# A change to a kernel

A Trainium2 kernel in Tile. Each change is traced through the code before it is run; then its result is given, and at the end why.

## The inputs

From the reference program:

~~~python
D_MODEL = 1024
BATCH = 1
SEQ = 1024
DEPTH = 1
N_GROUPS = 4
GROUP_W = D_MODEL // N_GROUPS
MIX_W = N_GROUPS * GROUP_W
HEADS = 4
HEAD_DIM = GROUP_W // HEADS
Q_BLOCK = 128
EPS = 1e-6
NSA_KV_DIM = HEAD_DIM
CMP_LEN = 32
CMP_STRIDE = 16
CMP_HIDDEN = 256
SLC_BLOCK = 64
SLC_TOPK = 16
WINDOW = 512
N_NSA_BRANCH = 3
DIFF_QK_DIM = HEAD_DIM // 2
DIFF_V_DIM = HEAD_DIM
RET_CHUNK = 128
SSM_HEAD_DIM = HEAD_DIM
SSM_HEADS = GROUP_W // SSM_HEAD_DIM
SSM_GROUPS = 2
SSM_STATE = 128
CONV_W = 4
CONV_CH = GROUP_W + 2 * SSM_GROUPS * SSM_STATE
SSM_CHUNK = 128
N_ALIBI_HEADS = 2 * HEADS
IN_W = sum(w for _, w in IN_LAYOUT)
kernel_name = "hymba_nsa_diff_retnet_ssd_trunk"
_first_inputs = setup_inputs
_narrow_inputs = setup_inputs
~~~

## The kernel

This version passes the check below. Parts that the changes do not touch are left out, as marked.

~~~python
import math
from contextlib import ExitStack
import ml_dtypes
import numpy as np
import concourse.bass as bass
import concourse.tile as tile
from concourse import mybir
from concourse._compat import with_exitstack
F32 = mybir.dt.float32
F32R = mybir.dt.float32r
BF16 = mybir.dt.bfloat16
AF = mybir.ActivationFunctionType
ALU = mybir.AluOpType
AX = mybir.AxisListType.X
PSUM = bass.MemoryType.PSUM
NOSYNC = mybir.DependencyInfo(mybir.DependencyClass.NoSync, mybir.DependencyReason.DATA)
S = 1024
D = 1024
P = 128
NT = S // P
HT = NT // 2
NK = D // P
EPS = 1e-6
LAM_INIT = 0.8 - 0.6 * math.exp(-0.3 * 0)
NEG = -3.0e38
WINDOW = 512
PRIO = 400
W_FIRST = {1: (0, 1), 3: (2, 3)}
X_GROUPS = ((0, 1), (2, 3), (4, 5), (6, 7))
R_DIFF, R_NSA = 2, 1
W_ATT, W_REC, W_PROJ = 420, 80, 660
LAG = 4
LEAD = 4
FIN = 1
X_CUT = 1
AHEAD = 3
FREE = 8
LO_POOL = 4
NSA_SLOPES = [2.0 ** (-(2 * i + 1)) for i in range(4)]
DIFF_SLOPES = [2.0 ** (-(2 * i + 2)) for i in range(4)]
OFF = {}
_o = 0
for _n, _w in (("nsa_q", 256), ("k_cmp", 64), ("v_cmp", 64), ("k_slc", 64), ("v_slc", 64),
               ("k_win", 64), ("v_win", 64), ("gate", 12), ("nsa_z", 256), ("diff_q", 256),
               ("diff_k", 256), ("diff_v", 256), ("diff_z", 256), ("ret_q", 256), ("ret_k", 256),
               ("ret_v", 256), ("ret_z", 256), ("ssm_z", 256), ("xbc", 768), ("dt", 4)):
    OFF[_n] = _o
    _o += _w
def shape_constants():
# ... lines 50 to 83 left out
def merge(*streams):
    live = [[g, 1.0 / n, 0.0] for g, n in streams]
    while live:
        waiting = []
        for s in sorted(live, key=lambda e: e[2]):
# ... lines 89 to 97 left out
            break
        else:
            raise RuntimeError("streams wait for each other")
def run(g):
    for _ in g:
        pass
def chain(*gens):
    for g in gens:
        yield from g
@with_exitstack
def hybrid_trunk_kernel(ctx: ExitStack, tc: tile.TileContext, a, out, dbg=None):
    nc = tc.nc
    V, A, T, G, SP = nc.vector, nc.scalar, nc.tensor, nc.gpsimd, nc.sync
    pool = ctx.enter_context(tc.tile_pool(name="sb", bufs=1))
    psum = ctx.enter_context(tc.tile_pool(name="ps", bufs=1, space=PSUM))
    dram = ctx.enter_context(tc.tile_pool(name="dr", bufs=1, space=bass.MemoryType.DRAM))
    RINGS = dict(wraw=(1, 4352), whi=(2, 4352), wlo=(2, 4352), ev=(3, 2048), e=(4, 2048), pth=(3, 2048),
                 ptl=(3, 2048), t=(8, 1024), u=(4, 1024), sm=(8, 32), sj=(2, 576), ch=(3, 1536), ce=(3, 1024))
    SLOTS = dict(h=16, b=15)
    rings = {n: pool.ring(b * sz, name="r_" + n) for n, (b, sz) in RINGS.items()}
    slots = {n: [pool.ring(4096, name=f"s_{n}{i}") for i in range(c)]
             for n, c in SLOTS.items()}
    held = {}
    wpieces = []
    uid = [0]
    def sb(tag, shape, dt=F32):
        uid[0] += 1
        name = f"{tag}{uid[0]}"
        if tag == "w":
            return wpieces.pop(0)
        if tag in rings:
            return rings[tag].tile(shape, dt, name=name, padded_shape=[P] + list(shape[1:]))
        assert slots[tag], tag + " has no free slot"
        s = slots[tag].pop(0)
        t = s.tile(shape, dt, name=name)
        held[t.tensor.name] = (tag, s)
        return t
    def free(*tiles):
        for t in tiles:
            tag, s = held.pop(t.tensor.name)
            slots[tag].append(s)
    def const(name, shape, dt=F32):
        return pool.tile(shape, dt, name=name, tag=name, bufs=1)
    PSB = dict(S=3, O=1, mm=2, R=2)
    PMAP = dict(S='S', PT='R', O='O', mm='mm', R='R')
    def ps(tag, shape):
        uid[0] += 1
        return psum.tile(shape, F32, name=f"{tag}{uid[0]}", tag=PMAP[tag], bufs=PSB[PMAP[tag]])
    pace = []
    def scores(tile_, *args, **kw):
        ins = T.matmul(tile_, *args, **kw)
        if kw["start"]:
            pace.append(ins)
    def paced(ins):
        if len(pace) > AHEAD + FREE:
            tc.add_manual_dep(ins.ins, pace[-1 - AHEAD].ins.name, NOSYNC, reason="pace")
    def bc(ap, n):
        return ap[:, :, None].to_broadcast([ap.shape[0], ap.shape[1], n])
    x = a["x"][0]
    xt = [sb("b", [P, D]) for _ in range(NT)]
    for c in range(X_CUT):
        cs = slice(c * D // X_CUT, (c + 1) * D // X_CUT)
# ... lines 160 to 162 left out
    ident, tri_le = tri[:, 0, :], tri[:, 1, :]
    nrow = sb("t", [NK, P])
    SP.dma_start(nrow, a["norm_w"][0].rearrange("(r c) -> r c", c=P))
    FIRST = [(OFF["diff_v"], 256), (OFF["gate"], 12), (OFF["dt"], 4)]
    w_raw = {}
    def load_first(q):
        w_raw[q], o = sb("b", [P, 2, 272]), 0
        for off, n in FIRST:
            SP.dma_start(w_raw[q][:, :, o:o + n],
                         a["w_in"][0].rearrange("(k p) c -> p k c", p=P)[:, 2 * q:2 * q + 2, off:off + n])
            o += n
# ... lines 174 to 186 left out
    mhalf = const("mhalf", [P, 32])
    G.memset(mhalf, -0.5)
    def rsqrt_mean(dst, ssq, n):
        V.tensor_scalar(dst, ssq, 1.0 / n, EPS, op0=ALU.mult, op1=ALU.add)
        G.tensor_tensor(dst, dst, mhalf[:, :dst.shape[-1]], op=ALU.pow)
# ... lines 192 to 211 left out
    def proj_t(cols, evac):
        w = weights(w_in, cols)
        for u in range(2):
# ... lines 215 to 223 left out
            yield
    def proj_n(cols, evac, w=None, step=True):
        c = sum(n for _, n in cols)
        w = w or weights(w_in, cols)
        for t in range(NT):
            hs = slice(t * P, (t + 1) * P)
            p = ps("mm", [P, c])
            for k in range(NK):
                paced(T.matmul(p, h_hi[k][:, hs], w[k][0], start=(k == 0), stop=False))
                T.matmul(p, h_hi[k][:, hs], w[k][1], start=False, stop=False)
                T.matmul(p, h_lo[k][:, hs], w[k][0], start=False, stop=(k == NK - 1))
                if step and k % 2 and k < NK - 1:
                    yield
            evac(t, p)
            yield
    def split(hi, lo, src, scale=1.0):
        A.activation(hi, src, AF.Copy, scale=scale)
        if scale == 1.0:
            V.tensor_tensor(lo, src, hi.bitcast(F32), op=ALU.subtract)
        else:
            V.scalar_tensor_tensor(lo, src, scale, hi.bitcast(F32), op0=ALU.mult, op1=ALU.subtract)
    def move(dst, src):
        SP.dma_start(dst.bitcast(F32), src.bitcast(F32))
    gates = const("gates", [P, NT, 12])
    dtraw = const("dtraw", [P, NT, 4])
    d_vd = dram.tile([P, 4, NT, P], F32R, name="d_vd")
    def evac_n1(t, p):
        st = sb("ev", [P, 4, P], F32R)
        pv = p[:, 0:256].rearrange("p (h d) -> p h d", h=4)
        split(st[:, :, 0:64], st[:, :, 64:128], pv)
        move(d_vd[:, :, t, :], st)
        V.tensor_copy(gates[:, t, :], p[:, 256:268])
        V.tensor_copy(dtraw[:, t, :], p[:, 268:272])
# ... lines 257 to 264 left out
            ss = sb("sm", [P, 2])
# ... lines 266 to 312 left out
    NVEC = [("nsa_pe_k", 16), ("nsa_pe_v", 16), ("ssm_conv_w", 24), ("ssm_conv_b", 6),
# ... lines 314 to 317 left out
        src = a[n][0]
# ... lines 319 to 334 left out
    V.tensor_copy(vec, pv[:, :nvec])
    def vcol(name, i):
        return vec[:, vofs[name] + i:vofs[name] + i + 1]
    d_kaug = dram.tile([3, 8, S], F32R, name="d_kaug")
    d_qaug = dram.tile([8, 8, S], F32R, name="d_qaug")
# ... lines 340 to 344 left out
    def stack_store(name, n):
        return dram.tile([2, n, S], F32R, name=name)
    d_dq, d_dk, d_nq = (stack_store("d_" + n, 256) for n in ("dq", "dk", "nq"))
    d_nk = stack_store("d_nk", P)
    def evac_split(store, j, scale=1.0):
        def f(u, p):
            hi, lo = sb("ev", [P, 512], F32R), sb("ev", [P, 512], F32R)
            split(hi, lo, p, scale)
            for i, e in enumerate((hi, lo)):
                move(store[i, j * P:(j + 1) * P, u * 512:u * 512 + 512], e)
        return f
# ... lines 356 to 368 left out
    def ln_small(y, d, w):
        V.tensor_copy(w[0], d.bitcast(mybir.dt.int32))
        V.tensor_scalar(w[0], w[0], math.log(2.0) / 2 ** 23, -(127 - 0.043) * math.log(2.0), op0=ALU.mult, op1=ALU.add)
        A.activation(w[1], w[0], AF.Exp, scale=-1.0)
        V.tensor_tensor(w[1], w[1], d, op=ALU.mult)
        V.tensor_scalar(w[2], w[1], 1.0, None, op0=ALU.add)
        V.reciprocal(w[2], w[2])
        V.scalar_tensor_tensor(w[1], w[1], -1.0, w[2], op0=ALU.add, op1=ALU.mult)
        V.tensor_tensor(w[2], w[1], w[1], op=ALU.mult)
        V.tensor_scalar(w[2], w[2], 2.0 / 3, 2.0, op0=ALU.mult, op1=ALU.add)
        V.tensor_tensor(w[1], w[1], w[2], op=ALU.mult)
        V.tensor_tensor(y, w[0], w[1], op=ALU.add)
    class Stats:
        def __init__(self, nb, u):
            self.nb, self.nc = nb, u + 1
            w = nb * HT
            self.t = sb("sj", [P, 144])
            self.nm = self.t[:, 0:self.nc * w].rearrange("p (b i c) -> p b i c", i=HT, c=self.nc)
            self.d = self.t[:, 2 * w:(2 + self.nc) * w].rearrange("p (b i c) -> p b i c", i=HT, c=self.nc)
            self.w = [self.t[:, (4 + j) * w:(5 + j) * w] for j in range(8)]
            if u:
                V.memset(self.t[:, 0:2 * w], -NEG)
                V.memset(self.t[:, 2 * w:4 * w], 0.0)
        def tile(self, s, b, i, c, bound=None):
            i %= HT
            nm = self.nm[:, b, i, c:c + 1]
            if bound is None:
                V.tensor_reduce(nm, s, axis=AX, op=ALU.max, negate=True)
            else:
                V.tensor_tensor_reduce(s, s, bound, -1.0, -NEG, ALU.add, ALU.min, nm)
            A.activation(s, s, AF.Exp, bias=nm, scale=1.0 if bound is None else -1.0,
                         accum_out=self.d[:, b, i, c:c + 1])
# ... lines 401 to 431 left out
        def rows(self, d_sh):
            n = self.nb * HT
            p = ps("PT", [P, P])
            T.transpose(p[:2 * n, :], self.t[:, 0:2 * n], ident)
            sh = sb("t", [P, P], F32R)
            A.activation(sh[:2 * n, :], p[:2 * n, :], AF.Copy)
            move(d_sh.rearrange("r (i c) -> (r i) c", c=P), sh[:2 * n, :])
    def diag_bound(w):
        return bounds[:, 640 - w:640]
    def pair(m):
        return m[:, None, :].to_broadcast([P, 2, P])
    consts_r = {}
    def const_r(name, shape):
        if name not in consts_r:
            consts_r[name] = const(name, shape, F32R)
        return consts_r[name]
    y_diff = {}
    d_sd = [[dram.tile([4, S // 2], F32R, name="d_sd%d%d" % (h, u)) for u in range(2)] for h in range(4)]
    d_sn = [[dram.tile([6, S // 2], F32R, name="d_sn%d%d" % (h, u)) for u in range(2)] for h in range(4)]
    def diff_rows(h, u):
# ... lines 452 to 455 left out
        st = Stats(2, u)
        for i in range(HT * u, HT * u + HT):
            n = (i + 1) * P
            for c0 in range(0, n, 512):
                c1 = min(n, c0 + 512)
                if c1 - c0 <= 256:
                    s = ps("S", [P, 2, 256])
# ... lines 463 to 465 left out
                    for m in range(2):
                        st.tile(s[:, m, :c1 - c0], m, i, c0 // 512, diag_bound(c1 - c0))
                    yield
                    continue
                for m in range(2):
                    s = ps("S", [P, 512])
                    scores(s[:, :max(256, c1 - c0)], qa[h, m][0:100, i * P:n], ka[h, m][0:100, c0:max(c1, c0 + 256)],
                             start=True, stop=True)
                    st.tile(s[:, :c1 - c0], m, i, c0 // 512, diag_bound(c1 - c0) if c1 == n else None)
                    yield
        st.shifts()
        for _ in range(LAG):
            yield
        st.rows(d_sd[h][u])
        for m in range(2):
            move(qa[h, m][98:100, 512 * u:512 * u + 512], d_sd[h][u][2 * m:2 * m + 2, :])
        yield
    def score_t(s, w, parts, mask_lo, mask_hi):
        last = len(parts) - 1
        masks = [m for m in (mask_lo, mask_hi) if m is not None]
        for n, (k, q) in enumerate(parts):
            scores(s[:k.shape[-1], :q.shape[-1]], k, q, start=(n == 0), stop=(n == last and not masks))
        for n, (c, mk_) in enumerate(masks):
            kk = parts[0][0].shape[-1]
            T.matmul(s[:kk, c:c + mk_.shape[-1]], ident_bf[:kk, :kk], mk_, start=False, stop=(n == len(masks) - 1))
    def pv(o, e, vv, c0, w, first, last, hi_eng):
        kk = e.shape[0]
        hi, lo = sb("pth", [P, 512], F32R), sb("ptl", [P, 512], F32R)
        if hi_eng is A:
            A.activation(hi[:kk, :w], e, AF.Copy)
        else:
            G.tensor_scalar(hi[:kk, :w], e, 1.0, 1.0, op0=ALU.mult, op1=ALU.mult)
        V.tensor_tensor(lo[:kk, :w], e, hi[:kk, :w].bitcast(F32), op=ALU.subtract)
        T.matmul(o[:, c0:c0 + w], vv, hi[:kk, :w], start=first, stop=False)
        T.matmul(o[:, c0:c0 + w], vv, lo[:kk, :w], start=False, stop=last)
    def halves(dst, o):
        A.activation(dst, o[64:128, :], AF.Copy)
        V.tensor_tensor(dst, o[0:64, :], dst, op=ALU.add)
    def wide(q, lo, hi):
        a = min(lo, hi - 256)
        return q[:, a:hi], lo - a
    def diff_out(h, u):
# ... lines 508 to 512 left out
        for kb in range(nk):
# ... lines 514 to 516 left out
            if w <= 256:
                s = ps("S", [P, 2, 256])
# ... lines 519 to 524 left out
                es = [e[:, 0, :w], e[:, 1, :w]]
            for m in range(2 if w > 256 else 0):
                s = ps("S", [P, 512])
                q, x0 = wide(qa[h, m][0:100], lo, hi)
                score_t(s, w, [(ka[h, m][0:100, kb * P:kb * P + P], q)],
                        (x0, m_causal_t) if kb * P >= 512 * u else None, None)
                e = sb("e", [P, 512])
                A.activation(e[:, :w], s[:, x0:x0 + w], AF.Exp)
                es.append(e[:, :w])
            V.scalar_tensor_tensor(es[0], es[1], neglam, es[0], op0=ALU.mult, op1=ALU.add)
            pv(o, es[0], vd[h][:, kb, :], lo - 512 * u, w, kb == 0, kb == nk - 1, A)
            yield
        halves(y_diff[j][64 * h2:64 * h2 + 64, 512 * u:512 * u + 512], o)
        yield
        if u:
            free(qa[h, 0], qa[h, 1], ka[h, 0], ka[h, 1], vd[h])
        if h2:
            diff_finish(j, u)
            yield
    d_ret = dram.tile([S, 256], F32, name="d_ret")
    d_ssm = dram.tile([S, 256], F32, name="d_ssm")
    def diff_finish(j, u):
        y = y_diff[j][:, u * 512:u * 512 + 512]
        p = ps("R", [P, 8, 64])
        pf = p.rearrange("p a d -> p (a d)")
        for t in range(4):
            T.transpose(pf[:, t * P:t * P + P], y[:, t * P:t * P + P], ident)
        sq, st = sb("e", [P, 8, 64]), sb("sm", [P, 8])
        A.activation(sq, p, AF.Square)
        V.tensor_reduce(st, sq, axis=AX, op=ALU.add)
        rsqrt_mean(st, st, 64)
        V.tensor_tensor(sq, p, bc(st, 64), op=ALU.mult)
        sf = sq.rearrange("p a d -> p (a d)")
        p2 = ps("R", [P, 512])
        for t in range(4):
            T.transpose(p2[:, t * P:t * P + P], sf[:, t * P:t * P + P], ident)
        A.activation(y, p2, AF.Copy)
    dtt = const("dtt", [P, 3, 32])
    lng = const("lng", [P, 12, NT])
    ex = const("ex", [P, 3, 32])
    ncs = const("ncs", [P, 64])
    d_cs = dram.tile([2, 32, P], F32, name="d_cs")
    hst = const("hst", [P, 2, P])
    cwh = const("cwh", [P, 30])
    def ssd_prep():
# ... lines 570 to 576 left out
        def hb(ap):
            return ap[:, None, :].to_broadcast([P, NT, 4])
        def v3(ap):
            return ap.rearrange("p (c h) -> p c h", h=4)
        V.tensor_tensor(v3(u[:, 0:32]), dtraw, hb(b[:, 0:4]), op=ALU.add)
        V.tensor_scalar(u[:, 32:128].rearrange("p (g t) -> p t g", t=NT), gates, -1.0, None, op0=ALU.mult)
        V.scalar_tensor_tensor(w, u, -1.0, u, op0=ALU.mult, op1=ALU.max)
        A.activation(e, w, AF.Exp, scale=-1.0)
        V.tensor_scalar(w, e, 2.0, None, op0=ALU.add)
        V.reciprocal(r, w)
        V.tensor_tensor(s, e, r, op=ALU.mult)
        V.tensor_tensor(s2, s, s, op=ALU.mult)
# ... lines 589 to 591 left out
        V.scalar_tensor_tensor(acc, acc, 1.0, s, op0=ALU.add, op1=ALU.mult)
        V.tensor_scalar(w, u, 0.0, None, op0=ALU.max)
        V.scalar_tensor_tensor(sp, acc, 2.0, w, op0=ALU.mult, op1=ALU.add)
        V.tensor_copy(dt, sp[:, 0:32])
        V.tensor_scalar(lng, sp[:, 32:128].rearrange("p (g t) -> p g t", t=NT), -1.0, None, op0=ALU.mult)
        free(big)
        V.tensor_tensor(v3(da), v3(dt), hb(b[:, 4:8]), op=ALU.mult)
        p = ps("R", [P, 32])
        T.matmul(p, ones, da, start=True, stop=True)
        dhl, c4, tot, cst = sb("t", [P, 64]), sb("t", [P, 32]), sb("t", [P, 96]), sb("t", [P, P])
        V.tensor_scalar(c4, p, 4.0, None, op0=ALU.mult)
        V.tensor_tensor(dhl[:, 0:32], da, c4, op=ALU.add)
        V.tensor_tensor(dhl[:, 0:32], dhl[:, 0:32], c4, op=ALU.subtract)
        V.tensor_tensor(dhl[:, 32:64], da, dhl[:, 0:32], op=ALU.subtract)
        pc = ps("R", [P, 256])
        T.matmul(pc[:, 0:64], tri_le, dhl, start=True, stop=True)
# ... lines 608 to 621 left out
    d_conv = dram.tile([6, P, S], F32, name="d_conv")
    def evac_conv(i):
        tl = const("tl%d" % i, [P, 3])
        def f(u, p):
            acc = sb("ev", [P, 512])
            A.activation(acc, p, AF.Identity, bias=cwh[:, 24 + i:25 + i], scale=cwh[:, 18 + i:19 + i])
            for w in range(3):
                d = 3 - w
                cw = cwh[:, 6 * w + i:6 * w + i + 1]
                V.scalar_tensor_tensor(acc[:, d:], p[:, :512 - d], cw, acc[:, d:], op0=ALU.mult, op1=ALU.add)
                if u:
                    V.scalar_tensor_tensor(acc[:, :d], tl[:, w:3], cw, acc[:, :d], op0=ALU.mult, op1=ALU.add)
            if u == 0:
                V.tensor_copy(tl, p[:, 509:512])
            th = sb("ev", [P, 512])
            A.activation(th, acc, AF.Tanh)
            V.scalar_tensor_tensor(acc, th, 1.0, acc, op0=ALU.add, op1=ALU.mult)
            SP.dma_start(d_conv[i, :, u * 512:u * 512 + 512], acc)
        return f
    def ssd_group(g):
        dt, da, dd = dtt[:, 0, :], dtt[:, 1, :], dtt[:, 2, :]
        for c in range(NT):
            cs = slice(c * P, (c + 1) * P)
            hc = slice(c * 4 + 2 * g, c * 4 + 2 * g + 2)
            ch = sb("ch", [P, 3, P])
            SP.dma_start(ch, d_conv[g:6:2, :, cs].rearrange("a p c -> p a c"))
            xT, bT, cT = ch[:, 0, :], ch[:, 1, :], ch[:, 2, :]
            p1 = ps("R", [P, 384])
            T.transpose(p1[:, 0:128], xT, ident)
            T.transpose(p1[:, 128:256], bT, ident)
            T.matmul(p1[:, 256:384], bT, cT, start=True, stop=True)
            xb = sb("t", [P, 3, P])
            A.activation(xb, p1.rearrange("p (a c) -> p a c", a=3), AF.Copy)
            xn = xb[:, 0, :].rearrange("p (h d) -> p h d", h=2)
            xs = sb("t", [P, 2, 2, 64])
            G.tensor_tensor(xs[:, 0], xn, bc(dt[:, hc], 64), op=ALU.mult)
            G.tensor_tensor(xs[:, 1], xn, bc(dd[:, hc], 64), op=ALU.mult)
            seg, csl = sb("t", [P, 2, P]), sb("t", [P, 2, P])
            SP.dma_start(seg, d_cs[0:1, hc, :].to_broadcast([P, 2, P]))
            SP.dma_start(csl, d_cs[1:2, hc, :].to_broadcast([P, 2, P]))
            G.tensor_tensor(csl, csl, pair(m_causal_t), op=ALU.add)
            for h in range(2):
                k = c * 4 + 2 * g + h
                V.scalar_tensor_tensor(seg[:, h, :], seg[:, h, :], ncs[:, k:k + 1], csl[:, h, :], op0=ALU.add,
                                       op1=ALU.add)
                A.activation(seg[:, h, :], seg[:, h, :], AF.Exp, bias=ncs[:, 32 + k:33 + k], scale=1.0)
            V.tensor_tensor(seg, xb[:, 2:3, :].to_broadcast([P, 2, P]), seg, op=ALU.mult)
            p3 = ps("R", [P, 384])
            T.matmul(p3[:, 128:256], cT, hst[:, g, :], start=True, stop=True)
            T.matmul(p3[:, 256:384], xb[:, 1, :], xs[:, 1], start=True, stop=True)
            for h in range(2):
                T.matmul(p3[:, h * 64:h * 64 + 64], seg[:, h, :], xs[:, 0, h, :], start=True, stop=True)
            hv = hst[:, g, :].rearrange("p (h d) -> p h d", h=2)
            G.tensor_tensor(hv, hv, bc(ex[:, 2, hc], 64), op=ALU.mult)
            V.tensor_tensor(hst[:, g, :], hst[:, g, :], p3[:, 256:384], op=ALU.add)
            y = sb("t", [P, 2, 2, 64])
            V.tensor_tensor(y[:, 0], p3[:, 128:256].rearrange("p (h d) -> p h d", h=2), bc(ex[:, 0, hc], 64),
                            op=ALU.mult)
            G.tensor_tensor(y[:, 1], xn, bc(dskip[:, 2 * g:2 * g + 2], 64), op=ALU.mult)
            G.tensor_tensor(y[:, 0], y[:, 0], y[:, 1], op=ALU.add)
            V.tensor_tensor(y[:, 0], p3[:, 0:128].rearrange("p (h d) -> p h d", h=2), y[:, 0], op=ALU.add)
            SP.dma_start(d_ssm[cs, g * P:(g + 1) * P].rearrange("p (h d) -> p h d", h=2), y[:, 0])
            yield
    d_rqk = dram.tile([2, 2, P, S], F32, name="d_rqk")
    d_rv = dram.tile([S, 256], F32, name="d_rv")
    def evac_rqk(i, j):
        def f(u, p):
            e = sb("ev", [P, 512])
            A.activation(e, p, AF.Copy)
            SP.dma_start(d_rqk[i, j, :, u * 512:u * 512 + 512], e)
        return f
    def evac_rv(t, p):
        e = sb("ev", [P, 256])
        A.activation(e, p, AF.Copy)
        SP.dma_start(d_rv[t * P:(t + 1) * P, :], e)
    sbd = const("sbd", [P, P])
    def ret_pair(j):
        V.memset(sbd, 0.0)
        for c in range(NT):
            cs = slice(c * P, (c + 1) * P)
            ch = sb("ch", [P, 3, P])
            SP.dma_start(ch[:, 0:2, :], d_rqk[:, j, :, cs].rearrange("a p c -> p a c"))
            SP.dma_start(ch[:, 2, :], d_rv[cs, j * P:(j + 1) * P])
            q, k, v = ch[:, 0, :], ch[:, 1, :], ch[:, 2, :]
            v3 = v.rearrange("p (h d) -> p h d", h=2)
            w = sb("u", [P, 2, P])
            p1 = ps("R", [P, 3, P])
            T.transpose(p1[:, 1, :], k, ident)
            for h in range(2):
                hs = slice(64 * h, 64 * h + 64)
                pw = p1[:, 2 * h, :]
                T.matmul(pw, k[hs, :], q[hs, :], start=True, stop=True)
                V.tensor_tensor(w[:, h, :], pw, c_dec[:, 256 * j + P * h:256 * j + P * h + P], op=ALU.mult)
            kv = sb("u", [P, 2, P])
            A.activation(kv[:, 0, :], p1[:, 1, :], AF.Copy)
            G.tensor_tensor(kv[:, 1, :].rearrange("p (h d) -> p h d", h=2), v3, bc(c_zeta[:, 2 * j:2 * j + 2], 64),
                            op=ALU.mult)
            qx = sb("u", [P, P])
            G.tensor_tensor(qx, q, c_xi[:, j * P:(j + 1) * P], op=ALU.mult)
            p2 = ps("R", [P, 2, P])
# ... lines 722 to 725 left out
            T.matmul(p2[:, 1, :], kv[:, 0, :], kv[:, 1, :], start=True, stop=True)
            for h in range(2):
                hs = slice(64 * h, 64 * h + 64)
                V.scalar_tensor_tensor(sbd[hs, hs], sbd[hs, hs], c_cd[hs, j:j + 1], p2[hs, 1, hs],
                                       op0=ALU.mult, op1=ALU.add)
            o = sb("u", [P, 2, 2, 64])
            st = sb("sm", [P, 8])
            pv = p2[:, 0, :].rearrange("p (h d) -> p h d", h=2)
            V.tensor_reduce(st[:, 0:2], pv, axis=AX, op=ALU.add)
            V.tensor_scalar(st[:, 0:2], st[:, 0:2], 1.0 / 64, None, op0=ALU.mult)
            V.tensor_tensor(o[:, 0], pv, bc(st[:, 0:2], 64), op=ALU.subtract)
            G.tensor_tensor(o[:, 1], o[:, 0], o[:, 0], op=ALU.mult)
            V.tensor_reduce(st[:, 2:4], o[:, 1], axis=AX, op=ALU.add)
            rsqrt_mean(st[:, 4:6], st[:, 2:4], 64)
            V.tensor_tensor(o[:, 0], o[:, 0], bc(st[:, 4:6], 64), op=ALU.mult)
            SP.dma_start(d_ret[cs, j * P:(j + 1) * P].rearrange("p (h d) -> p h d", h=2), o[:, 0])
            yield
    q1, q2, k1, k2 = {}, {}, {}, {}
    vvs = {}
    d_vs = dram.tile([2, P, NT, P], F32R, name="d_vs")
    def load_nsa_k(n):
        bs = slice(64, 128) if n == "win" else slice(0, 64)
        k1[n], k2[n] = sb("b", [P, S], F32R), sb("b", [P, S], F32R)
        move(k1[n][0:64, :], d_nk[0, bs, :])
        move(k1[n][64:128, :], d_nk[1, bs, :])
        move(k2[n][0:64, :], d_nk[0, bs, :])
        move(k2[n][64:72, :], d_kaug[2 if n == "win" else 1])
    def evac_nsa_v(u, p):
        vt = sb("ev", [P, 512])
        A.activation(vt, p, AF.Copy)
        pt = ps("PT", [P, 4, P])
        for t in range(4):
            T.transpose(pt[:, t, :], vt[:, t * P:(t + 1) * P], ident)
        for b, n in enumerate(("slc", "win")):
            e = sb("ev", [P, 4, P], F32R)
            split(e[:, :, 0:64], e[:, :, 64:128], pt[:, :, b * 64:b * 64 + 64])
            move(d_vs[b, :, 4 * u:4 * u + 4, :], e)
    def load_nsa_v():
        for b, n in enumerate(("slc", "win")):
            vvs[n] = sb("b", [P, NT, P], F32R)
            move(vvs[n], d_vs[b])
    def load_nsa_q(h):
        q1[h], q2[h] = sb("b", [P, S], F32R), sb("b", [P, S], F32R)
        hs = slice(64 * h, 64 * h + 64)
        move(q1[h][0:64, :], d_nq[0, hs, :])
        move(q1[h][64:128, :], d_nq[0, hs, :])
        move(q2[h][0:64, :], d_nq[1, hs, :])
        move(q2[h][64:72, :], d_qaug[h])
    d_kv = dram.tile([P, S], F32, name="d_kv")
    def evac_cmp(u, p):
        ev = sb("ev", [P, 512])
        A.activation(ev, p, AF.Copy)
        SP.dma_start(d_kv[:, u * 512:u * 512 + 512], ev)
    k1cz, k2cz = const("k1c", [P, 3, 64], F32R), const("k2c", [P, 3, 64], F32R)
    k1c, k2c = k1cz[:, 1, :], k2cz[:, 1, :]
    vvc = const("vvc", [P, 2, P], F32R)
    def compress():
        V.tensor_scalar(vvc, tri, 0.0, None, op0=ALU.mult)
# ... lines 784 to 787 left out
        for i, n in enumerate("kv"):
            blk = sb("b", [P, 16, 64])
            ks = sb("b", [P, S])
            rows_ = slice(0, 64) if n == "k" else slice(64, 128)
            SP.dma_start(ks[0:64, :], d_kv[rows_, :])
            SP.dma_start(ks[64:128, 0:1023], d_kv[rows_, 1:1024])
            V.memset(blk[:, :, 63:64], 0.0)
            src = ks[:, 0:1008].rearrange("p (n l) -> p n l", l=16)
            pe = vofs["nsa_pe_" + n]
            for jj in range(16):
                if jj < 8:
                    s = src[:, :, 2 * jj:2 * jj + 1]
                else:
                    s = ks[:, 16:1024].rearrange("p (n l) -> p n l", l=16)[:, :, 2 * jj - 16:2 * jj - 15]
                G.tensor_scalar(blk[:, jj, 0:63], s.rearrange("p n l -> p (n l)"),
                                vec[:, pe + jj:pe + jj + 1], 1.0, op0=ALU.add, op1=ALU.mult)
            free(ks)
            blks.append(blk)
            yield
        p = ps("R", [P, 256])
# ... lines 808 to 821 left out
        A.activation(th, p, AF.Tanh, scale=0.5)
        V.tensor_scalar(th, th, 0.5, 0.5, op0=ALU.mult, op1=ALU.add)
        V.tensor_tensor(th, p, th, op=ALU.mult)
        p = ps("R", [P, 2, P])
# ... lines 826 to 829 left out
        p = ps("R", [P, P])
# ... lines 831 to 844 left out
    def nsa_rows(h, u):
# ... lines 846 to 848 left out
        st = Stats(3, u)
        s = ps("S", [P, 256])
# ... lines 851 to 859 left out
        s = ps("S", [P, 2, P])
# ... lines 861 to 865 left out
        V.tensor_reduce(by_row(nm), by_n(s), axis=AX, op=ALU.max, negate=True)
        V.tensor_scalar(nm, nm, 1e30, None, op0=ALU.min)
# ... lines 868 to 872 left out
        for i in range(HT * u, HT * u + HT):
            qs = slice(i * P, (i + 1) * P)
            small = []
            for bi, b in ((2, "win"), (1, "slc")):
                b0 = max(0, i - 4) if b == "win" else 0
                n = (i + 1 - b0) * P
                for c0 in range(0, n, 512):
# ... lines 880 to 888 left out
                    s = ps("S", [P, 512])
# ... lines 890 to 892 left out
                    st.tile(s[:, c0 - x0:c1 - x0], bi, i, c0 // 512, bound)
                    yield
            if small:
                s, xs = ps("S", [P, 2, 256]), [0, 0]
# ... lines 897 to 903 left out
                for bi, b, b0, n, c0 in small:
                    st.tile(s[:, bi - 1, xs[bi - 1]:w], bi, i, c0 // 512, diag_bound(w - xs[bi - 1]))
# ... lines 906 to 913 left out
    def nsa_out(h, u):
        hp, h2 = divmod(h, 2)
        if h2 == 0 and u == 0:
            y_nsa[hp] = sb("b", [P, S])
        us = slice(512 * u, 512 * u + 512)
        o = ps("O", [P, 512])
        s = ps("S", [P, 2, P])
        for j in range(2):
            T.transpose(s[:, j, :], e_cmp[h, u][:, j, :], ident)
        hl = [sb(n, [P, 2, P], F32R) for n in ("pth", "ptl")]
        split(hl[0], hl[1], s)
# ... lines 925 to 930 left out
        for kb in range(4 * u + 4):
            for b in ("win", "slc"):
                lo, hi = max(512 * u, kb * P), 512 * u + 512
                edge = b == "win" and kb * P + 5 * P <= hi
                if edge:
                    hi = kb * P + 5 * P
                (small if hi - lo <= 256 else groups).append((b, kb, lo, hi, edge))
        groups = [[g] for g in groups] + [small[i:i + 2] for i in range(0, len(small), 2)]
        for gi, g in enumerate(groups):
            wb = 256 if len(g) == 2 else 512
            s = ps("S", [P, len(g), wb])
            for j, (b, kb, lo, hi, edge) in enumerate(g):
# ... lines 943 to 945 left out
                T.matmul(s[:, j, :hi - a0], k2[b][0:72, kb * P:kb * P + P], q2[h][0:72, a0:hi], start=False,
                         stop=not (edge or diag) and j == len(g) - 1)
            for on, x, m in ((diag, lo - a0, m_causal_t), (edge, hi - a0 - P, m_lower_t)):
                if on:
                    T.matmul(s[:, :, x:x + P], ident_bf, m[:, None, :].to_broadcast([P, len(g), P]), start=False,
                             stop=m is m_lower_t or not edge)
            xa, xb = min(e[2] - min(e[2], e[3] - 256) for e in g), hi - a0
            e, hl = sb("e", [P, len(g), wb]), [sb(n, [P, len(g), wb], F32R) for n in ("pth", "ptl")]
            e, hl = e[:, :, :xb - xa], [t[:, :, :xb - xa] for t in hl]
            A.activation(e, s[:, :, xa:xb], AF.Exp)
            if gi % LO_POOL == LO_POOL - 1:
                A.activation(hl[0], e, AF.Copy)
                G.tensor_tensor(hl[1], e, hl[0].bitcast(F32), op=ALU.subtract)
            else:
                G.tensor_scalar(hl[0], e, 1.0, 1.0, op0=ALU.mult, op1=ALU.mult)
                V.tensor_tensor(hl[1], e, hl[0].bitcast(F32), op=ALU.subtract)
            for j, (b, kb, lo, hi, edge) in enumerate(g):
                x = lo - min(lo, hi - 256) - xa
# ... lines 964 to 966 left out
            yield
        halves(y_nsa[hp][64 * h2:64 * h2 + 64, us], o)
        yield
        if u:
            free(q1[h], q2[h])
            if h == 3:
                for b in ("win", "slc"):
                    free(k1[b], k2[b], vvs[b])
    mix_hi, mix_lo = {}, {}
    d_z = dram.tile([6, P, S], F32, name="d_z")
    def mix_tiles(ct):
        mix_hi[ct], mix_lo[ct] = sb("h", [P, S], F32R), sb("h", [P, S], F32R)
    def evac_z(ct):
        def f(u, p):
            th = sb("ev", [P, 512])
            A.activation(th, p, AF.Tanh, scale=0.5)
            V.scalar_tensor_tensor(th, th, 1.0, p, op0=ALU.add, op1=ALU.mult)
            SP.dma_start(d_z[ct, :, u * 512:u * 512 + 512], th)
        return f
    def gated(ct, us, src, scal):
        pr = sb("ev", [P, 512])
        SP.dma_start(pr, d_z[ct, :, us])
        V.scalar_tensor_tensor(pr, src, scal, pr, op0=ALU.mult, op1=ALU.mult)
        A.activation(mix_hi[ct][:, us], pr, AF.Copy)
        V.tensor_tensor(mix_lo[ct][:, us], pr, mix_hi[ct][:, us].bitcast(F32), op=ALU.subtract)
    d_zs = dram.tile([S, 256], F32, name="d_zs")
    def evac_zs(t, p):
        th = sb("ev", [P, 256])
        A.activation(th, p, AF.Tanh, scale=0.5)
        V.scalar_tensor_tensor(th, th, 1.0, p, op0=ALU.add, op1=ALU.mult)
        SP.dma_start(d_zs[t * P:(t + 1) * P, :], th)
    def ssm_rows(u):
        us = slice(u * 512, u * 512 + 512)
        yr, zr = sb("h", [P, 4, 256]), sb("h", [P, 4, 256])
        SP.dma_start(yr, d_ssm[us, :].rearrange("(t p) c -> p t c", p=P))
        SP.dma_start(zr, d_zs[us, :].rearrange("(t p) c -> p t c", p=P))
        yield
        V.scalar_tensor_tensor(yr, yr, 0.5, zr, op0=ALU.mult, op1=ALU.mult)
        st = sb("sm", [P, 8])
        for t in range(4):
            A.activation(zr[:, t, :], yr[:, t, :], AF.Square, accum_out=st[:, t:t + 1])
        yield
        rsqrt_mean(st[:, 4:8], st[:, 0:4], 256)
        V.tensor_tensor(yr, yr, bc(st[:, 4:8], 256), op=ALU.mult)
        free(zr)
        yield
        for j in range(2):
            p = ps("PT", [P, 512])
            for t in range(4):
                T.transpose(p[:, t * P:(t + 1) * P], yr[:, t, j * P:(j + 1) * P], ident)
            w = vcol("ssm_norm_w", j)
            A.activation(mix_hi[6 + j][:, us], p, AF.Copy, scale=w)
            V.scalar_tensor_tensor(mix_lo[6 + j][:, us], p, w, mix_hi[6 + j][:, us].bitcast(F32),
                                   op0=ALU.mult, op1=ALU.subtract)
            yield
        free(yr)
    def ret_rows(u):
        us = slice(u * 512, u * 512 + 512)
        yr = sb("h", [P, 4, 256])
        SP.dma_start(yr, d_ret[us, :].rearrange("(t p) c -> p t c", p=P))
        yield
        for j in range(2):
            p = ps("PT", [P, 512])
            for t in range(4):
                T.transpose(p[:, t * P:(t + 1) * P], yr[:, t, j * P:(j + 1) * P], ident)
            gated(4 + j, us, p, wret[:, j:j + 1])
            yield
        free(yr)
    ORDER = (2, 3, 6, 7, 4, 5)
    d_part = dram.tile([S, D], F32, name="d_part")
    def out_weights(ks, c, tags=("wraw", "whi", "wlo")):
        raw, hi, lo = [sb(t, [P, len(ks), 512], d) for t, d in zip(tags, (F32, F32R, F32R))]
        for j, k in enumerate(ks):
            SP.dma_start(raw[:, j, :], w_out[:, k, c * 512:c * 512 + 512])
            A.activation(hi[:, j, :], raw[:, j, :], AF.Copy)
            G.tensor_tensor(lo[:, j, :], raw[:, j, :], hi[:, j, :].bitcast(F32), op=ALU.subtract)
        held_ = [t for t in (hi, lo) if t.tensor.name in held]
        return {k: (hi[:, j, :], lo[:, j, :]) for j, k in enumerate(ks)}, held_
    def out_sum(t, ks, w):
        hs = slice(t * P, (t + 1) * P)
        p = ps(("mm", "R")[t % 2], [P, 512])
        for n, k in enumerate(ks):
            hi, lo = w[k]
            paced(T.matmul(p, mix_hi[k][:, hs], hi, start=(n == 0), stop=False))
            T.matmul(p, mix_hi[k][:, hs], lo, start=False, stop=False)
            T.matmul(p, mix_lo[k][:, hs], hi, start=False, stop=(n == len(ks) - 1))
            yield
        return p
    def out_partial(w):
        for c in range(2):
            cs = slice(c * 512, c * 512 + 512)
            taken = []
            for n in range(0, 6, 2):
                if ORDER[n] in w:
                    continue
                tags = ("wraw", "whi", "wlo") if n < 4 else ("wraw", "b", "b")
                more, b = out_weights(ORDER[n:n + 2], c, tags)
                w.update(more)
                taken += b
            for t in range(NT):
                r = sb("ev", [P, 512])
                SP.dma_start(r, x[t * P:(t + 1) * P, cs])
                p = yield from out_sum(t, ORDER, w)
                V.tensor_tensor(r, p, r, op=ALU.add)
                SP.dma_start(d_part[t * P:(t + 1) * P, cs], r)
                yield
            free(*taken)
            w = {}
    def out_final():
# ... lines 1076 to 1080 left out
        def close(t, r, add=None, square=None):
            def later(ins, other):
                if other is not None:
                    tc.add_manual_dep(ins.ins, other.ins.name, NOSYNC, reason="order")
            for c in range(2):
                cs = slice(c * 512, c * 512 + 512)
                if c == 0 or t >= NT - FIN:
                    later(V.scalar_tensor_tensor(r[:, cs], r[:, cs], sq[:, t, 3:4], fw[:, cs], op0=ALU.mult,
                                                 op1=ALU.mult), add)
                else:
                    later(A.activation(r[:, cs], r[:, cs], AF.Copy, scale=sq[:, t, 3:4]), square)
                    G.tensor_tensor(r[:, cs], r[:, cs], fw[:, cs], op=ALU.mult)
                SP.dma_start(out[0, t * P:(t + 1) * P, cs], r[:, cs])
            free(r)
        before = None
        for t in range(NT):
            r = sb("b", [P, D])
            SP.dma_start(r, d_part[t * P:(t + 1) * P, :])
            for c in range(2):
                cs = slice(c * 512, c * 512 + 512)
                p = yield from out_sum(t, (0, 1), w[c])
                add = V.tensor_tensor(r[:, cs], p, r[:, cs], op=ALU.add)
                junk2 = sb("ev", [P, 512])
                square = A.activation(junk2, r[:, cs], AF.Square, scale=D ** -0.5, accum_out=sq[:, t, c:c + 1])
            V.scalar_tensor_tensor(sq[:, t, 2:3], sq[:, t, 0:1], EPS, sq[:, t, 1:2], op0=ALU.add, op1=ALU.add)
            G.tensor_tensor(sq[:, t, 3:4], sq[:, t, 2:3], mhalf[:, 0:1], op=ALU.pow)
            if before:
                close(*before, add, square)
# ... lines 1109 to 1111 left out
    def cols(name, i=0):
        return [(OFF[name] + i * P, P)]
    def pt(name, j, evac):
        return proj_t(cols(name, j), evac)
    run(pt("diff_q", 0, evac_split(d_dq, 0, 32.0 ** -0.5)))
    run(pt("diff_k", 0, evac_split(d_dk, 0)))
    V.tensor_tensor(lamt[:, 0:3:2, :], lamt[:, 0:3:2, :], lamt[:, 1:4:2, :], op=ALU.mult)
    V.tensor_reduce(lam[:, 0:2], lamt[:, 0:3:2, :], axis=AX, op=ALU.add)
    A.activation(lam[:, 0:2], lam[:, 0:2], AF.Exp)
    V.tensor_tensor(lam[:, 2:3], lam[:, 1:2], lam[:, 0:1], op=ALU.subtract)
    V.tensor_scalar(lam[:, 2:3], lam[:, 2:3], -LAM_INIT, None, op0=ALU.add)
    done = set()
    wret = const("wret", [P, 4])
    V.tensor_scalar(wret[:, 0:2], vec[:, vofs["ret_gn_w"]:vofs["ret_gn_w"] + 2], 0.5, None, op0=ALU.mult)
    V.tensor_scalar(wret[:, 2:3], vcol("subln", 0), 0.5 * (1.0 - LAM_INIT), None, op0=ALU.mult)
    def projections():
        run(ssd_prep())
        yield from pt("diff_q", 1, evac_split(d_dq, 1, 32.0 ** -0.5))
        yield from pt("diff_k", 1, evac_split(d_dk, 1))
        done.add("diff1")
        yield from proj_t([(OFF["k_cmp"], 128)], evac_cmp)
        done.add("cmp")
        yield from proj_t([(OFF["k_slc"], 64), (OFF["k_win"], 64)], evac_split(d_nk, 0))
        yield from pt("nsa_q", 0, evac_split(d_nq, 0, 0.125))
        yield from proj_t([(OFF["v_slc"], 64), (OFF["v_win"], 64)], evac_nsa_v)
        yield from pt("nsa_q", 1, evac_split(d_nq, 1, 0.125))
        done.add("nsa")
        yield from pt("xbc", 0, evac_conv(0))
        yield from pt("ret_q", 0, evac_rqk(0, 0))
        yield from pt("xbc", 2, evac_conv(2))
        yield from pt("ret_k", 0, evac_rqk(1, 0))
        yield from pt("xbc", 4, evac_conv(4))
        yield from proj_n([(OFF["ret_v"], 256)], evac_rv)
        done.update(("conv0", "ret0"))
        yield from pt("xbc", 1, evac_conv(1))
        yield from pt("ret_q", 1, evac_rqk(0, 1))
        yield from pt("xbc", 3, evac_conv(3))
        yield from pt("ret_k", 1, evac_rqk(1, 1))
        yield from pt("xbc", 5, evac_conv(5))
        done.update(("conv1", "ret1"))
        yield from proj_n([(OFF["ssm_z"], 256)], evac_zs)
        done.add("ssm_z")
        for ct, n in ((2, "diff_z"), (4, "ret_z"), (0, "nsa_z")):
            for j in range(2):
                yield from pt(n, j, evac_z(ct + j))
        w_out0 = out_weights(ORDER[0:2], 0)[0]
        free(*h_hi, *h_lo)
        yield from need("diff_out")
        for ct in range(2, 8):
            mix_tiles(ct)
        for u in range(2):
            us = slice(u * 512, u * 512 + 512)
            for j in range(2):
                gated(2 + j, us, y_diff[j][:, us], wret[:, 2:3])
                yield
            yield from need("rec")
            yield from ssm_rows(u)
            yield from ret_rows(u)
        free(y_diff[0], y_diff[1])
        for ct in range(2):
            mix_tiles(ct)
        done.add("mixed")
        yield from out_partial(w_out0)
        yield from out_final()
    proj = projections()
    done.add("diff0")
    def need(what):
        while what not in done:
            yield False
    def attention():
        for u in range(2):
            yield from diff_rows(0, u)
        for h in range(8):
# ... lines 1185 to 1190 left out
            if h == 4:
                done.add("diff_out")
            for u in range(2):
                nxt = diff_rows(h + 1, u) if h < 3 else nsa_rows(h - 3, u) if h < 7 else None
                cur = diff_out(h, u) if h < 4 else nsa_out(h - 4, u)
                if nxt and u == 0:
                    yield from lead(nxt, cur)
                yield from zipped(nxt, cur, R_DIFF if h < 4 else R_NSA)
                if h == 7:
                    yield from need("mixed")
                    us = slice(u * 512, u * 512 + 512)
                    for hp in range(2):
                        gated(hp, us, y_nsa[hp][:, us], 0.5)
                        yield
        free(y_nsa[0], y_nsa[1])
        done.add("nsa_mixed")
    def lead(a_, b_):
        while next(a_) is False:
            yield False
        for _ in range(LEAD):
            next(b_)
            yield
    def zipped(a_, b_, r):
        live = {0: a_, 1: b_}
        if a_ is None:
            del live[0]
        while live:
            for i, n in ((0, r), (1, 1)):
                for _ in range(n if i in live else 0):
                    step = next(live[i], "end")
                    while step is False:
# ... lines 1222 to 1227 left out
    def recurrent():
        yield from need("cmp")
        yield from compress()
        done.add("compressed")
        yield from need("conv0")
        yield from need("ret0")
        yield from zipped(ssd_group(0), ret_pair(0), 1)
        yield from need("conv1")
        yield from need("ret1")
        yield from zipped(ssd_group(1), ret_pair(1), 1)
        done.add("rec")
    def lifted(g, offset):
        while True:
            with tc.high_priority(offset=offset):
                try:
                    step = next(g)
                except StopIteration:
                    return
            yield step
    att_, rec_ = lifted(attention(), PRIO), lifted(recurrent(), PRIO)
    merge((att_, W_ATT), (rec_, W_REC), (proj, W_PROJ))
_INS = ["x", "norm_w", "w_in", "w_out", "nsa_pe_k", "nsa_pe_v", "nsa_w_ck1", "nsa_w_ck2", "nsa_w_cv1",
        "nsa_w_cv2", "diff_lam_q1", "diff_lam_k1", "diff_lam_q2", "diff_lam_k2", "diff_subln_w", "ret_gn_w",
        "ssm_conv_w", "ssm_conv_b", "ssm_dt_bias", "ssm_A_log", "ssm_D", "ssm_norm_w", "final_norm_w"]
def kernel(**inputs):
# ... lines 1253 to 1258 left out
    for n, v in given.items():
        arrays[f"in_{n}_dram"] = v
        aps[n] = nc.dram_tensor(f"in_{n}_dram", v.shape, mybir.dt.from_np(v.dtype), kind="ExternalInput").ap()
    out = nc.dram_tensor("out_0_dram", (1, S, D), F32, kind="ExternalOutput").ap()
# ... lines 1263 to 1267 left out
~~~

## The check

Each version is built for the chip and then run in the instruction-level simulator with its race detector on. The run must end, and the outputs must be finite and agree with the reference within bounds. A version can fail by a data race, a semaphore race, a deadlock, NaN or inf, wrong values, a read of memory that it has not written, or a refusal by the build. The simulator fills memory that was never written with NaN and refuses most reads of bytes that still belong to an earlier tile. Tile gives a tile its slot at its first write; tiles of one tag take their slots in the order in which the code first writes them, while other ready work may be reordered; a deadlock over slots is found when the kernel is built. The race detector takes semaphore waits and drains, with what follows from them, as order. Queue order serves between TensorE's matmuls and transposes, except in the row-tile case below; on another engine it does not order a compute instruction's write after an earlier compute instruction's read, whatever the distance. It also counts as data races, when nothing orders them, two engines on one PSUM bank and 32-partition quadrant, reads included; two matmuls from different row tiles of one tiling mode into one bank and quadrant; and two Pool instructions in which different Q7 cores both read or both write the same 16 partitions, the cores being counted from each operand's start partition. A wait on an engine's compute instruction covers its earlier compute instructions. Most reads of SBUF or PSUM bytes last written under another tensor's name are refused, padding included.

## Change 1, to the kernel above

~~~diff
--- before.py
+++ after.py
@@ -28,7 +28,7 @@
 W_FIRST = {1: (0, 1), 3: (2, 3)}
 X_GROUPS = ((0, 1), (2, 3), (4, 5), (6, 7))
 R_DIFF, R_NSA = 2, 1
-W_ATT, W_REC, W_PROJ = 420, 80, 660
+W_ATT, W_REC, W_PROJ = 420, 110, 660
 LAG = 4
 LEAD = 4
 FIN = 1
@@ -541,8 +541,10 @@
         if h2:
             diff_finish(j, u)
             yield
-    d_ret = dram.tile([S, 256], F32, name="d_ret")
-    d_ssm = dram.tile([S, 256], F32, name="d_ssm")
+    d_ret = dram.tile([2, P, S], F32, name="d_ret")
+    d_ssm = dram.tile([S, P], F32, name="d_ssm")
+    d_ssmT = dram.tile([2, P, S], F32, name="d_ssmT")
+    d_zs = dram.tile([S, 256], F32, name="d_zs")
     def diff_finish(j, u):
         y = y_diff[j][:, u * 512:u * 512 + 512]
         p = ps("R", [P, 8, 64])
@@ -646,6 +648,10 @@
             ch = sb("ch", [P, 3, P])
             SP.dma_start(ch, d_conv[g:6:2, :, cs].rearrange("a p c -> p a c"))
             xT, bT, cT = ch[:, 0, :], ch[:, 1, :], ch[:, 2, :]
+            if g:
+                yr, zr = sb("t", [P, 256]), sb("t", [P, 256])
+                SP.dma_start(yr[:, 0:128], d_ssm[cs, :])
+                SP.dma_start(zr, d_zs[cs, :])
             p1 = ps("R", [P, 384])
             T.transpose(p1[:, 0:128], xT, ident)
             T.transpose(p1[:, 128:256], bT, ident)
@@ -679,9 +685,24 @@
                             op=ALU.mult)
             G.tensor_tensor(y[:, 1], xn, bc(dskip[:, 2 * g:2 * g + 2], 64), op=ALU.mult)
             G.tensor_tensor(y[:, 0], y[:, 0], y[:, 1], op=ALU.add)
-            V.tensor_tensor(y[:, 0], p3[:, 0:128].rearrange("p (h d) -> p h d", h=2), y[:, 0], op=ALU.add)
-            SP.dma_start(d_ssm[cs, g * P:(g + 1) * P].rearrange("p (h d) -> p h d", h=2), y[:, 0])
-            yield
+            yo = yr[:, 128:256].rearrange("p (h d) -> p h d", h=2) if g else y[:, 0]
+            V.tensor_tensor(yo, p3[:, 0:128].rearrange("p (h d) -> p h d", h=2), y[:, 0], op=ALU.add)
+            if not g:
+                SP.dma_start(d_ssm[cs, :].rearrange("p (h d) -> p h d", h=2), yo)
+            yield
+            if g:
+                st, yt = sb("sm", [P, 2]), sb("t", [P, 2, P])
+                G.tensor_tensor(yr, yr, zr, op=ALU.mult)
+                A.activation(zr, yr, AF.Square, scale=0.5 / 16, accum_out=st[:, 0:1])
+                V.tensor_scalar(st[:, 1:2], st[:, 0:1], EPS, None, op0=ALU.add)
+                G.tensor_tensor(st[:, 1:2], st[:, 1:2], mhalf[:, 0:1], op=ALU.pow)
+                V.tensor_scalar(yr, yr, st[:, 1:2], 0.5, op0=ALU.mult, op1=ALU.mult)
+                p = ps("R", [P, 2, P])
+                for j in range(2):
+                    T.transpose(p[:, j, :], yr[:, j * P:(j + 1) * P], ident)
+                    A.activation(yt[:, j, :], p[:, j, :], AF.Copy, scale=vcol("ssm_norm_w", j))
+                SP.dma_start(d_ssmT[:, :, cs].rearrange("j p c -> p j c"), yt)
+                yield
     d_rqk = dram.tile([2, 2, P, S], F32, name="d_rqk")
     d_rv = dram.tile([S, 256], F32, name="d_rv")
     def evac_rqk(i, j):
@@ -738,7 +759,11 @@
             V.tensor_reduce(st[:, 2:4], o[:, 1], axis=AX, op=ALU.add)
             rsqrt_mean(st[:, 4:6], st[:, 2:4], 64)
             V.tensor_tensor(o[:, 0], o[:, 0], bc(st[:, 4:6], 64), op=ALU.mult)
-            SP.dma_start(d_ret[cs, j * P:(j + 1) * P].rearrange("p (h d) -> p h d", h=2), o[:, 0])
+            yield
+            pt, ot = ps("R", [P, P]), sb("t", [P, P])
+            T.transpose(pt, o[:, 0].rearrange("p h d -> p (h d)"), ident)
+            A.activation(ot, pt, AF.Copy)
+            SP.dma_start(d_ret[j, :, cs], ot)
             yield
     q1, q2, k1, k2 = {}, {}, {}, {}
     vvs = {}
@@ -983,55 +1008,19 @@
             V.scalar_tensor_tensor(th, th, 1.0, p, op0=ALU.add, op1=ALU.mult)
             SP.dma_start(d_z[ct, :, u * 512:u * 512 + 512], th)
         return f
+    def halve(ct, us, src):
+        A.activation(mix_hi[ct][:, us], src, AF.Copy)
+        (V, G)[ct % 2].tensor_tensor(mix_lo[ct][:, us], src, mix_hi[ct][:, us].bitcast(F32), op=ALU.subtract)
     def gated(ct, us, src, scal):
         pr = sb("ev", [P, 512])
         SP.dma_start(pr, d_z[ct, :, us])
         V.scalar_tensor_tensor(pr, src, scal, pr, op0=ALU.mult, op1=ALU.mult)
-        A.activation(mix_hi[ct][:, us], pr, AF.Copy)
-        V.tensor_tensor(mix_lo[ct][:, us], pr, mix_hi[ct][:, us].bitcast(F32), op=ALU.subtract)
-    d_zs = dram.tile([S, 256], F32, name="d_zs")
+        halve(ct, us, pr)
     def evac_zs(t, p):
         th = sb("ev", [P, 256])
         A.activation(th, p, AF.Tanh, scale=0.5)
         V.scalar_tensor_tensor(th, th, 1.0, p, op0=ALU.add, op1=ALU.mult)
         SP.dma_start(d_zs[t * P:(t + 1) * P, :], th)
-    def ssm_rows(u):
-        us = slice(u * 512, u * 512 + 512)
-        yr, zr = sb("h", [P, 4, 256]), sb("h", [P, 4, 256])
-        SP.dma_start(yr, d_ssm[us, :].rearrange("(t p) c -> p t c", p=P))
-        SP.dma_start(zr, d_zs[us, :].rearrange("(t p) c -> p t c", p=P))
-        yield
-        V.scalar_tensor_tensor(yr, yr, 0.5, zr, op0=ALU.mult, op1=ALU.mult)
-        st = sb("sm", [P, 8])
-        for t in range(4):
-            A.activation(zr[:, t, :], yr[:, t, :], AF.Square, accum_out=st[:, t:t + 1])
-        yield
-        rsqrt_mean(st[:, 4:8], st[:, 0:4], 256)
-        V.tensor_tensor(yr, yr, bc(st[:, 4:8], 256), op=ALU.mult)
-        free(zr)
-        yield
-        for j in range(2):
-            p = ps("PT", [P, 512])
-            for t in range(4):
-                T.transpose(p[:, t * P:(t + 1) * P], yr[:, t, j * P:(j + 1) * P], ident)
-            w = vcol("ssm_norm_w", j)
-            A.activation(mix_hi[6 + j][:, us], p, AF.Copy, scale=w)
-            V.scalar_tensor_tensor(mix_lo[6 + j][:, us], p, w, mix_hi[6 + j][:, us].bitcast(F32),
-                                   op0=ALU.mult, op1=ALU.subtract)
-            yield
-        free(yr)
-    def ret_rows(u):
-        us = slice(u * 512, u * 512 + 512)
-        yr = sb("h", [P, 4, 256])
-        SP.dma_start(yr, d_ret[us, :].rearrange("(t p) c -> p t c", p=P))
-        yield
-        for j in range(2):
-            p = ps("PT", [P, 512])
-            for t in range(4):
-                T.transpose(p[:, t * P:(t + 1) * P], yr[:, t, j * P:(j + 1) * P], ident)
-            gated(4 + j, us, p, wret[:, j:j + 1])
-            yield
-        free(yr)
     ORDER = (2, 3, 6, 7, 4, 5)
     d_part = dram.tile([S, D], F32, name="d_part")
     def out_weights(ks, c, tags=("wraw", "whi", "wlo")):
@@ -1143,14 +1132,13 @@
         yield from pt("xbc", 4, evac_conv(4))
         yield from proj_n([(OFF["ret_v"], 256)], evac_rv)
         done.update(("conv0", "ret0"))
+        yield from proj_n([(OFF["ssm_z"], 256)], evac_zs)
         yield from pt("xbc", 1, evac_conv(1))
         yield from pt("ret_q", 1, evac_rqk(0, 1))
         yield from pt("xbc", 3, evac_conv(3))
         yield from pt("ret_k", 1, evac_rqk(1, 1))
         yield from pt("xbc", 5, evac_conv(5))
         done.update(("conv1", "ret1"))
-        yield from proj_n([(OFF["ssm_z"], 256)], evac_zs)
-        done.add("ssm_z")
         for ct, n in ((2, "diff_z"), (4, "ret_z"), (0, "nsa_z")):
             for j in range(2):
                 yield from pt(n, j, evac_z(ct + j))
@@ -1165,8 +1153,16 @@
                 gated(2 + j, us, y_diff[j][:, us], wret[:, 2:3])
                 yield
             yield from need("rec")
-            yield from ssm_rows(u)
-            yield from ret_rows(u)
+            for j in range(2):
+                y = sb("ev", [P, 512])
+                SP.dma_start(y, d_ssmT[j, :, us])
+                halve(6 + j, us, y)
+                yield
+            for j in range(2):
+                y = sb("ev", [P, 512])
+                SP.dma_start(y, d_ret[j, :, us])
+                gated(4 + j, us, y, wret[:, j:j + 1])
+                yield
         free(y_diff[0], y_diff[1])
         for ct in range(2):
             mix_tiles(ct)
~~~

### Trace

1. Hunks in order.
 - `W_REC` 80 to 110: merge pacing only.
 - `d_ret` becomes [2,P,S] and `d_ssm` [S,P]; `d_ssmT` [2,P,S] is new; `d_zs` moves up.
 - `ssd_group`, g=1: two new "t" tiles `yr`, `zr` (1024 B each), loaded by SP.
 - `ssd_group` tail: `yo` in `yr[:,128:256]`; after a yield, `st` ("sm"), `yt` ("t", 1024 B), `p` ("R", 1024 B in one bank), two transposes, three activations, store to `d_ssmT`.
 - `ret_pair`: a yield, `pt` ("R"), `ot` ("t", 512 B), store to `d_ret[j,:,cs]`.
 - `halve` is added, `gated` calls it, `ssm_rows` and `ret_rows` go.
 - The ssm_z projection moves before xbc 1; `done.add("ssm_z")` goes.
 - The projection tail loads `d_ssmT` and `d_ret` into "ev" tiles.

2. Who writes `d_ssm` before group 1 reads it? `zipped(ssd_group(0), ret_pair(0), 1)` finishes before `ssd_group(1)` starts. For c=0, 3 and 7, group 0 writes rows 0:128, 384:512 and 896:1024, all 128 columns; group 1 reads the same `d_ssm[cs, :]`. Tile tracks the dependency. Closed.

3. Who writes `d_zs`? `evac_zs` stores rows t*P for t=0..7 inside `proj_n`, now completed before `done.update(("conv1", "ret1"))`, and group 1 starts after `need("conv1")`. The declaration precedes both closures. Closed. No printed line waits for "ssm_z"; parts of `attention` are left out, though its ordering use of that flag cannot be read.

4. Is the arithmetic kept? Before: y' = 0.5·y·z, mean of y'² over 256 = sum (yz)²/1024. Now `Square, scale=0.5 / 16` gives (yz/32)², summed (yz)²/1024; EPS is added, power -0.5 taken, and `yr` is multiplied by that and 0.5. Equal. `st[:,0:1]` is written by `accum_out`, `st[:,1:2]` by Vector, before their reads. `vcol("ssm_norm_w", j)` is [P,1], as before. `halve` splits into hi and lo. Closed.

5. Do layouts fit? The transpose of `yr[:, j*P:(j+1)*P]` puts channels on partitions and tokens on columns; it is stored at `d_ssmT[j,:,cs]` and read at `[j,:,us]`. For ret, `o[:,0]` as [P,128] becomes [channel, token] at `d_ret[j,:,cs]`; `gated(4 + j, ...)` expects that. In `ret_pair`, `pt` is a local name and does not disturb the outer function. Engines: Pool touches only SBUF in the new lines (`yr`, `zr`, `st`, `mhalf`, `mix_hi`, `mix_lo`, and `src`, which is an "ev" tile). The Trainium skill's PSUM page bars GpSimd from PSUM; no new Pool operand lies there. Closed.

6. PSUM "R" has 2 buffers. `ssd_group` takes p1, p3, p; `ret_pair` p1, p2, pt. Does any early one have a reader after a later one's first write? p1 is drained into `xb` before p3; p3's last reader is the `yo` add, before the yield; p2's last reader is the `o` subtraction, before its yield. `p` at [P,2,P] needs 1024 B of a 2048 B bank. No cycle comes from the tag itself.

7. Does "t" still suffice? `RINGS` gives `t=(8, 1024)`, and `rings` makes `pool.ring(b * sz)` = 8192 B per partition. The padded shape is the tile's own shape. Before the change, one ssd trip took xb 1536 + xs 1024 + seg 1024 + csl 1024 + y 1024 = 5632 B.
 Now at g=1, c=0, in order of first write, with offsets relative to `yr`:
 - yr 0..1024
 - zr 1024..2048
 - xb 2048..3584
 - xs 3584..4608
 - seg 4608..5632
 - csl 5632..6656
 - y 6656..7680
 - yt 7680..8704

 The ring ends after 8192 B, so `yt` comes round onto bytes 0..512 of `yr`. Any `ot` (512 B) from `ret_pair`, any `sh` from `st.rows`, or a tail skipped at the wrap, falls in between and only moves `yt` further over `yr`. The same sum holds for c=3 and c=7.

8. Is `yr` dead when `yt` is first written? The lines are
 `T.transpose(p[:, j, :], yr[:, j * P:(j + 1) * P], ident)`
 `A.activation(yt[:, j, :], p[:, j, :], AF.Copy, ...)`
 inside `for j in range(2)`. Order: transpose 0, activation 0 (first write of `yt`, which is when it gets its space), transpose 1 (reads `yr[:,128:256]`), activation 1. `yr` is released only after all its accessors, transpose 1 among them. So activation 0 waits for transpose 1.

9. Could transpose 1 run ahead of activation 0 and free `yr`? Its output `p[:,1,:]` lies in the same bank and quadrants as `p[:,0,:]`, which activation 0 reads. The PSUM page of the Trainium skill says a TensorE write against a ScalarE read of one bank and quadrant collides even at disjoint columns, and that such pairs must be guarded by bank. Tile orders same-bank pairs of two engines within one tensor in code order. So transpose 1 waits for activation 0, which waits for the release of `yr`, which waits for transpose 1. The cycle involves no timing.

10. Could the ring place `yt` elsewhere, say over the dead `xb`? By then xb, xs, seg and csl can be free, so a placement that searched for any hole would escape. The name `ring` and the byte sizes (a 1536 B tile in a 1024 B-unit ring) point to cyclic placement, but the allocator itself is not printed. That is the remaining doubt. If placement is cyclic, the size of `yt` alone decides: 7680 + 1024 exceeds 8192 by 512.

11. Remaining places. "sm" holds 8 × 32 B; `st` [P,2] takes 8 B and is short-lived. "ev" is 3 × 2048: in the tail, `y` and `pr` of one `gated` are both live, 4096 of 6144 B, and neither waits on a later tile. "u" in `ret_pair`: w 1024 + kv 1024 + qx 512 + o 1024 = 3584 of 4096 B; `o` now lives across a yield, but the next trip's tiles come after its transpose in code. `ot` has no later reader of an older tile in its own stream. "h" loses the users `yr` and `zr`, which only frees slots.

12. Weighing. Values, layouts, DRAM ordering and PSUM counts close. One fault is left: in `ssd_group(1)`, `yt` needs space held by `yr`, while the last read of `yr` is ordered behind the first write of `yt` through the shared bank of `p`. It depends on no run-time schedule, and the build would meet it while allotting ring space. The forecast is a deadlock at build, with the ring's unseen placement rule as the one uncertainty.

Verdict before the run: it deadlocks (chance of passing: 14 in 100).

### Result

The version deadlocked.

~~~text
DeadlockException: Deadlock detected!
Tile sj1226_6446 (needed by I-6447, InstMemset from kernel.py::390) is waiting for a slot of tag 'r_sj_73_13' of pool 'sb' (bufs=1); live tiles on the bytes of that tag's free slots: sj983_5373.
Tile ch1208_6355 (needed by I-6356, InstDMACopy from kernel.py::724) is waiting for a slot of tag 'r_ch_74_23' of pool 'sb' (bufs=1); live tiles on the bytes of that tag's free slots: ch1114_5971.
Tile ch1235_6478 (needed by I-6479, InstDMACopy from kernel.py::649) is waiting for a slot of tag 'r_ch_74_24' of pool 'sb' (bufs=1); live tiles on the bytes of that tag's free slots: ch1126_6061.
Tile ch1255_6547 (needed by I-6548, InstDMACopy from kernel.py::724) is waiting for a slot of tag 'r_ch_74_25' of pool 'sb' (bufs=1); live tiles on the bytes of that tag's free slots: ch1192_6286.
Tile t1087_5832 (needed by I-5840, InstActivation from kernel.py::703) is waiting for a slot of tag 'r_t_70_87' of pool 'sb' (bufs=1); live tiles on the bytes of that tag's free slots: t1045_5654.
Tile R1117_5977 (needed by I-5978, InstMatmult from kernel.py::656) is waiting for a slot of tag 'R' of pool 'ps' (bufs=2); all of that tag's slots are held by R1088_5838, R1101_5909.
Tile t1102_5910 (needed by I-5912, InstActivation from kernel.py::765) is waiting for a slot of tag 'r_t_70_88' of pool 'sb' (bufs=1); live tiles on the bytes of that tag's free slots: t1045_5654.
Tile b1675_8375 (needed by I-8376, InstDMACopy from kernel.py::1069) is waiting for a slot of tag 's_b10_102_9' of pool 'sb' (bufs=1); live tiles on the bytes of that tag's free slots: b1360_6966.
Tile t1178_6233 (needed by I-6234, InstActivation from kernel.py::883) is waiting for a slot of tag 'r_t_70_98' of pool 'sb' (bufs=1); live tiles on the bytes of that tag's free slots: t1116_5974.
Tile wraw1602_8003 (needed by I-8006, InstDMACopy from kernel.py::1029) is waiting for a slot of tag 'r_wraw_63_32' of pool 'sb' (bufs=1); live tiles on the bytes of that tag's free slots: wraw1499_7490.
[cut]
~~~

## Trying a fix

Steps 7 to 9 found it: t1087 is yt and R1088 is p. By neighbouring numbers t1045 is likely yr; t1102 (ot) waits on it too. To try: transposes before yt's first write, and a shorter ring span for yr, since a skipped tail could make y overlap yr.

~~~diff
--- before.py
+++ after.py
@@ -649,8 +649,4 @@
             SP.dma_start(ch, d_conv[g:6:2, :, cs].rearrange("a p c -> p a c"))
             xT, bT, cT = ch[:, 0, :], ch[:, 1, :], ch[:, 2, :]
-            if g:
-                yr, zr = sb("t", [P, 256]), sb("t", [P, 256])
-                SP.dma_start(yr[:, 0:128], d_ssm[cs, :])
-                SP.dma_start(zr, d_zs[cs, :])
             p1 = ps("R", [P, 384])
             T.transpose(p1[:, 0:128], xT, ident)
@@ -686,4 +682,8 @@
             G.tensor_tensor(y[:, 1], xn, bc(dskip[:, 2 * g:2 * g + 2], 64), op=ALU.mult)
             G.tensor_tensor(y[:, 0], y[:, 0], y[:, 1], op=ALU.add)
+            if g:
+                yr, zr = sb("t", [P, 256]), sb("t", [P, 256])
+                SP.dma_start(yr[:, 0:128], d_ssm[cs, :])
+                SP.dma_start(zr, d_zs[cs, :])
             yo = yr[:, 128:256].rearrange("p (h d) -> p h d", h=2) if g else y[:, 0]
             V.tensor_tensor(yo, p3[:, 0:128].rearrange("p (h d) -> p h d", h=2), y[:, 0], op=ALU.add)
@@ -701,4 +701,5 @@
                 for j in range(2):
                     T.transpose(p[:, j, :], yr[:, j * P:(j + 1) * P], ident)
+                for j in range(2):
                     A.activation(yt[:, j, :], p[:, j, :], AF.Copy, scale=vcol("ssm_norm_w", j))
                 SP.dma_start(d_ssmT[:, :, cs].rearrange("j p c -> p j c"), yt)
~~~

Both reads of yr now precede yt's first write, so no bank order closes a cycle. From y to yt the live span is 4096 of 8192 bytes, which leaves room for a skipped tail and for tiles of other streams between the yields. No space is added. The values are unchanged. The risk is a second wait hidden behind the first, in left-out users of "t" or "R". A pass is likely. Chance of passing: 80 in 100.

The patched version passed the check.

The pass confirms that the three hunks together remove the deadlock; the patched version was not run on a chip. The patch cures the fault. It gives up the early loads of `yr` and `zr` and the alternation of transposes and activations. The skipped tail that could make `y` overlap `yr` was not shown by the message. No other printed place needs the same repair.

## Why change 1 failed

The deciding rule, from `rings` and from the message, is that bytes of the 8192 B ring "t" are given out in code order and reused only after their tile's last access. A first write that comes before that access in code must not itself hold it back. Before the change, `ssm_rows` kept its `yr` and `zr` in "h" slots with an explicit `free`, and one `ssd_group` trip took 5632 B of "t" with none live across its yield.

On a chip. The build stops while the instructions are being ordered, so no program exists and nothing reaches a chip.

The trace in hindsight. Steps 7 to 9 decided it, and they hold in the sum 7680 + 1024 against 8192 and in the cycle through the bank of `p`. Step 7 has a false detail: "Any `ot` (512 B) from `ret_pair` ... falls in between". `zipped` runs the tail of `ssd_group(1)` before that of `ret_pair(1)`, so `ot` follows `yt` in each trip; the outcome is unchanged. That other tiles in between "only" move `yt` further over `yr` is also too strong: from 1536 B in between, `yt` would start past the end of `yr`.

Step 10 left the ring placement open. The message bears out the cyclic reading: `yt` waits on bytes of a live earlier tile, so no free hole elsewhere was used. Step 3 left open the use of the "ssm_z" flag in `attention`, which is partly left out; the patched version keeps that part of the change and passes. No second fault appeared.

To carry over. When a change adds long-lived tiles to a byte ring, sum the bytes in code order from each tile to its last access. If a later tile wraps onto it, check whether that last access waits for the later tile's first write, also through a shared PSUM bank.
